# A change to a kernel

A Trainium2 kernel in Tile. Each change is traced through the code before it is run; then its result is given, and at the end why.

## The inputs

From the reference program:

~~~python
D_MODEL = 1024
BATCH = 1
SEQ = 256
DEPTH = 4
N_MIXERS = 3
EXPAND = 2
D_INNER = EXPAND * D_MODEL
CONF_KERNEL = 31
SHORT_KERNEL = 3
FOX_HEADS = 16
FOX_HEAD_DIM = D_INNER // FOX_HEADS
Q_BLOCK = 128
NORM_EPS = 1e-6
N_A = (DEPTH + 2) // 3
N_B = (DEPTH + 1) // 3
N_C = DEPTH // 3
DEPTH_2 = 1
HEAD_DIM = 64
REL_BUCKETS = 32
REL_MAX_DIST = 2048
A_HEADS = 8
A_IDX_HEADS = 4
A_IDX_DIM = 64
A_TOPK_MAX = 256
B_HEADS = 8
B_KV_HEADS = 2
B_GROUP = B_HEADS // B_KV_HEADS
B_CMP_LEN = 32
B_CMP_STRIDE = 16
B_SEL_LEN = 64
B_SEL_TOPK_MAX = 16
B_WINDOW = 512
B_Q_BLOCK = 64
C_GROUPS = ((128, 1), (512, 4), (2048, 16))
C_HEADS_PER_GROUP = 4
C_HEADS = C_HEADS_PER_GROUP * len(C_GROUPS)
C_PAD = 2048
REL_HEADS = A_HEADS + B_HEADS + C_HEADS
D_FF = ((8 * D_MODEL + 3 * 256 - 1) // (3 * 256)) * 256
IN_TOTAL = sum(IN_SIZES)
_gather_rows = jax.vmap(lambda a, i: a[i])
_drawn_inputs = setup_inputs
def setup_inputs(seed=0):
    out = dict(first_inputs(seed))
    for name, value in second_inputs(seed + 1).items():
        if name != "x":
            out[name + "_2"] = value
    return out
def setup_inputs(seed=0):
    import zlib
    import numpy as np
    out = dict(_drawn_inputs(seed))
    spreads = {}
    factors = {'a_conv_b': 3.17,
     'a_ln_b': 5.69,
     'b_q_norm': 3.242,
     'b_k_norm': 3.532,
     'qk_norm_g_2': 2.785}
    for name, (base, spread) in spreads.items():
        noise = np.random.default_rng([zlib.crc32(name.encode()), seed]).standard_normal(out[name].shape)
        drawn = base * np.exp(spread * noise) if base else spread * noise
        out[name] = jnp.asarray(drawn.astype(out[name].dtype))
    for name, factor in factors.items():
        out[name] = (out[name] * factor).astype(out[name].dtype)
    return out
~~~

## The kernel

This version passes the check below. Parts that the changes do not touch are left out, as marked.

~~~python
import math
from contextlib import ExitStack
import numpy as np
import concourse.bass as bass
import concourse.tile as tile
from concourse import mybir
from concourse._compat import with_exitstack
F32 = mybir.dt.float32
F32R = mybir.dt.float32r
I32 = mybir.dt.int32
AF = mybir.ActivationFunctionType
OP = mybir.AluOpType
AX = mybir.AxisListType
PSUM = bass.MemoryType.PSUM
DRAM = bass.MemoryType.DRAM
EPS = 1e-6
NEG = -1e30
TAPS = 31
SEG = 128 + TAPS - 1
def shape_constants():
    f8 = np.float64
    c = {}
# ... lines 23 to 72 left out
def tile_kernel(ctx, tc, I, C, out, upto=99):
    nc = tc.nc
    D, E, S = 1024, 2048, 256
    ctx.enter_context(tc.manual_schedule())
    def pool(name, stack=ctx, bufs=1, **kw):
        return stack.enter_context(tc.tile_pool(name=name, bufs=bufs, **kw))
# ... lines 79 to 84 left out
    def nm(s):
        cnt[0] += 1
        return f"{s}_{cnt[0]}"
    def acc(shape=None):
        return pacc.tile(shape or [128, 512], F32, name=nm("acc"), tag="acc", bufs=4)
    def aux(shape=None):
        return pacc.tile(shape or [128, 512], F32, name=nm("aux"), tag="aux", bufs=3)
    ohalf = [None, 0]
    def otile():
        if ohalf[1] == 0:
            ohalf[0] = pacc.tile([128, 2, 256], F32, name=nm("o"), tag="o", bufs=1)
        ohalf[1] ^= 1
        return ohalf[0][:, 1 - ohalf[1], :]
    mm = nc.tensor.matmul
    UNITS, AHEAD = 6, 3
    class Weights:
        def __init__(self):
            self.specs, self.units, self.first = [], [], []
            self.raw, self.split, self.early, self.aside = {}, {}, set(), set()
            self.nd = self.nh = self.ns = self.pos = 0
        def add(self, key, src, kt, n, split=True):
            i = len(self.specs)
            self.first.append(len(self.units))
            self.specs.append((key, src, kt, n))
            u = max(1, 1024 // n) if split else kt
            for k0 in range(0, kt, u):
                self.units.append((i, k0, min(kt, k0 + u), split))
        def loads(self, n):
            while self.nd < min(n, len(self.specs)):
                key, src, kt, n_ = self.specs[self.nd]
                t = wp.tile([128, 2048], F32, name=nm("wr"), tag="raw", bufs=3)
                t = t[:, :kt * n_].rearrange("p (k n) -> p k n", n=n_)
                for k0, k1 in ((0, kt),) if self.nd > 1 else ((0, kt // 2), (kt // 2, kt)):
                    nc.sync.dma_start(out=t[:, k0:k1], in_=src[128 * k0:128 * k1].rearrange("(k p) n -> p k n", p=128))
                self.raw[self.nd] = t
                self.nd += 1
        def _hi(self, j):
            i, k0, k1, sp = self.units[j]
            self.loads(i + 1)
            r = self.raw[i][:, k0:k1, :]
            if not sp:
                self.split[j] = (r, r)
                return
            n = self.specs[i][3]
            hi, lo = (wp.tile([128, 1024], F32R, name=nm(x), tag=x, bufs=UNITS)[:, :(k1 - k0) * n].rearrange(
                "p (k n) -> p k n", n=n) for x in ("whi", "wlo"))
            nc.scalar.activation(out=hi, in_=r, func=AF.Copy)
            self.split[j] = (hi, lo)
        def _lo(self, j):
            i, k0, k1, sp = self.units[j]
            if sp and j not in self.early:
                hi, lo = self.split[j]
                (nc.gpsimd if j in self.aside else nc.vector).tensor_tensor(lo, self.raw[i][:, k0:k1, :], hi.bitcast(F32), op=OP.subtract)
        def lo_aside(self, j):
            if j < len(self.units):
                self.aside.add(j)
                self._lo(j)
                self.early.add(j)
        def ahead(self, n, nh=None):
            total = len(self.units)
            n = min(n, total)
            nh = min(n + 1 if nh is None else nh, total)
            while self.ns < n or self.nh < nh:
                while self.nh < min(self.ns + 2, nh):
                    self._hi(self.nh)
                    self.nh += 1
                if self.ns < n:
                    self._lo(self.ns)
                    self.ns += 1
            self.loads(self.units[n - 1][0] + 3)
        def get(self, key, ahead=AHEAD):
            c = 0
            while self.pos < len(self.units) and self.specs[self.units[self.pos][0]][0] == key:
                j = self.pos
                i, k0, k1, _ = self.units[j]
                self.pos += 1
                self.ahead(*(ahead(c) if callable(ahead) else (j + 1 + ahead,)))
                c += 1
                yield k0, k1 - k0, *self.split.pop(j)
    W = Weights()
    def plan_in(name, w, c0, n):
        kt = 4 if n > 256 else 8
        for h in range(8 // kt):
            W.add(name, w[128 * kt * h:128 * kt * (h + 1), c0:c0 + n], kt, n)
    def plan_out(name, w, kt):
        for c in range(kt // 2):
            W.add(name, w[256 * c:256 * c + 256, :], 2, D)
    def plan_A(L, j):
        w = I["a_w_in"][j]
        for c in range(4):
            plan_in(f"{L}g{c}", w, E + 512 * c, 512)
            plan_in(f"{L}v{c}", w, 512 * c, 512)
        for c in range(4):
            plan_in(f"{L}z{c}", w, 2 * E + 512 * c, 512)
        plan_out(f"{L}o", I["a_w_out"][j], 16)
    def plan_B(L):
        w = I["b_w_in"][0]
        for c in range(4):
            for s, k in enumerate("qkvz"):
                plan_in(f"{L}{k}{c}", w, E * s + 512 * c, 512)
                if c == s == 0:
                    W.add(f"{L}f", w[:, 4 * E:4 * E + 16], 8, 16)
        plan_out(f"{L}o", I["b_w_out"][0], 16)
    def plan_C(L):
        w = I["c_w_in"][0]
        for c in range(4):
            for k, s in (("u", 0), ("c", 2), ("b", 1), ("z", 3)):
                plan_in(f"{L}{k}{c}", w, E * s + 512 * c, 512)
        plan_out(f"{L}o", I["c_w_out"][0], 16)
# ... lines 194 to 210 left out
    def plan_F():
        w = I["w_ffn_in_2"][0]
        for c in range(6):
            n = 512 if c < 5 else 256
            plan_in(f"fg{c}", w, 512 * c, n)
            plan_in(f"fu{c}", w, 2816 + 512 * c, n)
        plan_out("fo", I["w_ffn_out_2"][0], 22)
# ... lines 218 to 225 left out
    def advance(q):
        while q:
            try:
                next(q[0])
                return True
            except StopIteration:
                q.pop(0)
        return False
    def bg():
        if every[0]:
            for q in (lanes[1], lanes[2], lanes[0]):
                advance(q)
            return
        for _ in lanes:
            turn[0] = (turn[0] + 1) % len(lanes)
            if advance(lanes[turn[0]]):
                return
    def later(gen, lane=0):
        lanes[lane].append(gen)
    def bg_until(*names):
        while any(x.__name__ in names for q in lanes for x in q):
            bg()
    def bg_all():
        while any(lanes):
            bg()
    X = glob.tile([128, 2, D], F32, name="X")
    ident = glob.tile([128, 128], F32, name="ident")
    ones = glob.tile([128, 128], F32, name="ones")
    causal = glob.tile([128, 128], F32, name="causal")
    hnh = glob.tile([128, 8, S], F32R, name="hnh")
    hnl = glob.tile([128, 8, S], F32R, name="hnl")
    mhalf = glob.tile([128, 1], F32, name="mhalf")
    nc.vector.memset(mhalf, -0.5)
    def rsq(x, n, p=128, pooled=False):
        y = tiny.tile([128, n], F32, name=nm("y"), tag=f"rsy{n}", bufs=3 if n <= 16 else 1)[:p]
        t = tiny.tile([128, n], F32, name=nm("t"), tag=f"rst{n}", bufs=3 if n <= 16 else 1)[:p]
        if n == 1:
            nc.gpsimd.tensor_tensor(y, x, mhalf, op=OP.pow)
            h = tiny.tile([128, n], F32, name=nm("h"), tag="rsh", bufs=3)[:p]
# ... lines 265 to 267 left out
        for _ in range(1 if n == 1 else 3):
# ... lines 269 to 282 left out
    def mean_eps(ss, n, dim, p=128):
        x = tiny.tile([128, n], F32, name=nm("ms"), tag=f"ms{n}", bufs=3)[:p]
        nc.vector.tensor_scalar(x, ss, 1.0 / dim, EPS, op0=OP.mult, op1=OP.add)
        return x
    xsp = pool("xs")
    gbc = glob.tile([128, D], F32, name="gbc")
    def load_gain(src):
        nc.sync.dma_start(out=gbc, in_=bass.AP(tensor=src.tensor, offset=src.offset, ap=[[0, 128], [1, D]]))
    def scratch():
        return xsp.tile([128, 512], F32, name=nm("xs"), tag="xs", bufs=4)
    XS = {}
    def add_res(t, h, ps, gain, then=True):
        s = slice(512 * h, 512 * h + 512)
        nc.vector.tensor_tensor(X[:, t, s], X[:, t, s], ps, op=OP.add)
        if gain is not None:
            if then:
                square(t, h)
        else:
            nc.sync.dma_start(out=out[0, 128 * t:128 * t + 128, s], in_=X[:, t, s])
    SS = {}
    def square(t, h, pooled=True):
        if h == 0:
            SS[t] = tiny.tile([128, 3], F32, name=nm("ss"), tag="ss", bufs=2)
            XS[t] = [scratch() for _ in range(2)]
            if pooled:
                nc.gpsimd.tensor_tensor(XS[t][0], X[:, t, 0:512], gbc[:, 0:512], op=OP.mult)
        s = slice(512 * h, 512 * h + 512)
        nc.scalar.activation(out=aux(), in_=X[:, t, s], func=AF.Square, scale=D ** -0.5, accum_out=SS[t][:, h:h + 1])
    def norm1(t, pooled=True):
        ss = SS[t]
        nc.vector.tensor_scalar(ss[:, 2:3], ss[:, 0:1], EPS, ss[:, 1:2], op0=OP.add, op1=OP.add)
        r = rsq(ss[:, 2:3], 1)
        if pooled:
            nc.vector.tensor_scalar(XS[t][0], XS[t][0], r, None, op0=OP.mult)
        for h in range(pooled, 2):
            s = slice(512 * h, 512 * h + 512)
            nc.vector.scalar_tensor_tensor(XS[t][h], X[:, t, s], r, gbc[:, s], op0=OP.mult, op1=OP.mult)
    def split_to(hi, lo, src):
        nc.scalar.activation(out=hi, in_=src, func=AF.Copy)
        nc.vector.tensor_tensor(lo, src, hi.bitcast(F32), op=OP.subtract)
    def norm2(t):
        for h in range(2):
            ps = aux([128, 4, 128])
            for j in range(4):
                nc.tensor.transpose(ps[:, j, :], XS[t][h][:, 128 * j:128 * j + 128], ident)
            s = (slice(None), slice(4 * h, 4 * h + 4), slice(128 * t, 128 * t + 128))
            split_to(hnh[s], hnl[s], ps)
    def proj_tok(key, n, hook=None, kt=8):
        ps = [acc()[:, :n] for _ in range(2)]
        def part(t, u):
            ts = slice(128 * t, 128 * t + 128)
            k0, nk, hi, lo = u
            for i in range(nk):
                k = k0 + i
                mm(ps[t], hnh[:, k, ts], hi[:, i, :], start=k == 0, stop=False)
                mm(ps[t], hnh[:, k, ts], lo[:, i, :], start=False, stop=False)
                mm(ps[t], hnl[:, k, ts], hi[:, i, :], start=False, stop=k == kt - 1)
        if hook:
            held = []
# ... lines 342 to 357 left out
    def units(key, ahead=AHEAD):
        base, last = 0, -1
        for k0, nk, hi, lo in W.get(key, ahead):
            if k0 <= last:
                base += last + 1
            last = k0 + nk - 1
            yield base + k0, nk, hi, lo
    def feat_group(ps, u, rhs, ktot):
        k0, nk, whi, wlo = u
        for mi in range(whi.shape[2] // 128):
            o = ps[mi // 2][:, mi % 2, :]
            ms = slice(128 * mi, 128 * mi + 128)
            for i in range(nk):
                k = k0 + i
                hi, lo = rhs(k)
                mm(o, whi[:, i, ms], hi, start=k == 0 and mi % 2 == 0, stop=False, skip_group_check=True)
                mm(o, whi[:, i, ms], lo, start=False, stop=False, skip_group_check=True)
                mm(o, wlo[:, i, ms], hi, start=False, stop=k == ktot - 1, skip_group_check=True)
    def hn_rhs(k):
        return hnh[:, k, :], hnl[:, k, :]
    def proj_flip(key, n):
        pt = proj_tok(key, n, hook=lambda: norm2(1))
# ... lines 380 to 382 left out
        def finish():
            ps = [acc([128, 2, S]) for _ in range(n // 256)]
            for j in range(n // 128):
                for t in range(2):
                    nc.tensor.transpose(ps[j // 2][:, j % 2, 128 * t:128 * t + 128], xs[t][:, 128 * j:128 * j + 128],
                                        ident)
            return ps
        return finish
    def proj_feat(key, n, mid=None):
        ps = [acc([128, 2, S]) for _ in range(n // 256)]
        for i, u in enumerate(units(key)):
            feat_group(ps, u, hn_rhs, 8)
            if mid and i == 1:
                mid()
            bg()
        return ps
    def out_proj(key, kt, lhs, gain):
        ps = [[acc(), acc()] for _ in range(2)]
        if gain is not None:
            load_gain(gain)
        def part(t, h, u):
            ts = slice(128 * t, 128 * t + 128)
            k0, nk, whi, wlo = u
            hs = slice(512 * h, 512 * h + 512)
            for i in range(nk):
                k = k0 + i
                hi, lo = lhs(k)
                mm(ps[t][h], hi[:, ts], whi[:, i, hs], start=k == 0, stop=False)
                mm(ps[t][h], hi[:, ts], wlo[:, i, hs], start=False, stop=False)
                mm(ps[t][h], lo[:, ts], whi[:, i, hs], start=False, stop=k == kt - 1)
# ... lines 413 to 461 left out
    class Gated:
        def __init__(self, stack, bufs):
            self.pool = pool(nm("gt"), stack)
            self.bufs, self.t, self.done = bufs, {}, set()
        def get(self, i):
            if i not in self.t:
                self.t[i] = [self.pool.tile([128, 4, S], F32R, name=nm("g"), tag=f"g{x}", bufs=self.bufs)
                             for x in "hl"]
            return self.t[i]
        def put_hi(self, k, n, src):
            nc.scalar.activation(out=self.get(k // 4)[0][:, k % 4:k % 4 + n], in_=src, func=AF.Copy)
        def put(self, k, n, src):
            self.put_hi(k, n, src)
            self.put_lo(k, n, src)
        def put_lo(self, k, n, src):
            hi, lo = (x[:, k % 4:k % 4 + n] for x in self.get(k // 4))
            nc.vector.tensor_tensor(lo, src, hi.bitcast(F32), op=OP.subtract)
            self.done.update(range(k, k + n))
        def lhs(self, k):
            while k not in self.done:
                bg()
            hi, lo = self.t[k // 4]
            return hi[:, k % 4], lo[:, k % 4]
    def tanh_half(ps):
        t = scratch()
        if len(ps.shape) == 3:
            t = t.rearrange("p (a b) -> p a b", b=S)
        nc.scalar.activation(out=t, in_=ps, func=AF.Tanh, scale=0.5)
        return t
    def head_norm(srcs, nh, hd, p, dup=False):
        n = nh * hd
        ss = tiny.tile([128, 2, nh], F32, name=nm("hss"), tag=f"hss{nh}", bufs=2)
# ... lines 494 to 499 left out
        def finish(t):
            q = p.tile([128, 256], F32, name=nm("hn"), tag=f"hn{t}", bufs=1) if dup else scratch()
# ... lines 502 to 513 left out
    def q_flow(fin, dst, gains):
        yield
        src = fin(0)
        yield
        to_feat(src, 0, dst, gains)
        src = fin(1)
        yield
        to_feat(src, 1, dst, gains)
    def to_feat(src, t, dst, gains):
        m = dst.shape[1]
        ps = aux([128, 4, 128])
# ... lines 525 to 534 left out
    def logits_exp(q, k, b0, b1, p, ebufs, m=None, den=None):
        if m is None:
            m, den = (tiny.tile([128, 2], F32, name=nm(x), tag=x, bufs=5) for x in ("mx", "den"))
        nmx = tiny.tile([128, 2], F32, name=nm("nmx"), tag="nmx", bufs=5)
        L = aux()
        mm(L[:, 0:128], q[:, 0:128], k[:, 0:128], start=True, stop=True)
        mm(L[:, 128:384], q[:, 128:256], k, start=True, stop=True)
        e = p.tile([128, 384], F32, name=nm("e"), tag="e", bufs=ebufs)
# ... lines 543 to 550 left out
    def weigh(e, w):
        nc.vector.tensor_scalar(e[:, 0:128], e[:, 0:128], w[0], None, op0=OP.mult)
        nc.vector.tensor_scalar(e[:, 128:384], e[:, 128:384], w[1], None, op0=OP.mult)
    def flip(e, p, bufs=2):
        ps = aux()
        for j in range(3):
            nc.tensor.transpose(ps[:, 128 * j:128 * j + 128], e[:, 128 * j:128 * j + 128], ident)
        pT = p.tile([128, 384], F32, name=nm("pT"), tag="pT", bufs=bufs)
        nc.scalar.activation(out=pT, in_=ps[:, :384], func=AF.Copy)
        return pT
    def pv(*heads, first, last):
        for o, v0, v1, pT in heads:
            mm(o, v0, pT[:, 0:256], start=first, stop=False, skip_group_check=True)
        for o, v0, v1, pT in heads:
            mm(o[:, 128:256], v1, pT[:, 256:384], start=False, stop=last, skip_group_check=True)
    class Conv:
        def __init__(self, j, side):
            self.stack = ExitStack()
            p = pool(nm("fc"), self.stack, side=side)
            self.Fh = p.tile([128, 256], F32R, name=nm("Fh"))
            self.Fl = p.tile([128, 256], F32R, name=nm("Fl"))
            self.Ai = p.tile([128, 2, SEG], F32, name=nm("Ai"))
            self.Wf = p.tile([128, 2, E], F32, name=nm("Wf"))
# ... lines 574 to 576 left out
            self.fr = self.sp.tile([128, 256], F32, name=nm("fr"))
            self.gr = self.sp.tile([96, 256], F32, name=nm("gr"))
            self.cr = self.sp.tile([96, E], F32, name=nm("cr"))
            nc.gpsimd.memset(self.cr, 0.0)
            for b in range(3):
                nc.gpsimd.dma_start(out=self.cr[32 * b:32 * b + TAPS, :], in_=I["a_conv_w"][j])
            nc.gpsimd.dma_start(out=self.gr, in_=C["gtap"])
            nc.gpsimd.dma_start(out=self.fr, in_=C["fmain"])
            nc.gpsimd.dma_start(out=self.Ai, in_=C["finv"].rearrange("r p t -> p r t"))
        def taps(self):
            yield
            yield
            gs = self.sp.tile([96, 256], F32R, name=nm("gs"))
            nc.scalar.activation(out=gs, in_=self.gr, func=AF.Copy)
            nc.vector.tensor_tensor(gs[64:96], self.gr[64:96], gs[64:96].bitcast(F32), op=OP.subtract)
            split_to(self.Fh, self.Fl, self.fr)
            css = []
            for c in range(4):
                cs = self.sp.tile([96, 512], F32R, name=nm("cs"), tag="cs", bufs=4)
                cr = self.cr[:, 512 * c:512 * c + 512]
                nc.scalar.activation(out=cs, in_=cr, func=AF.Copy)
                nc.vector.tensor_tensor(cs[32:64], cr[32:64], cs[32:64].bitcast(F32), op=OP.subtract)
                css.append(cs)
            yield
            for c in range(4):
                for r in range(2):
                    ps = aux()
                    mm(ps, gs[:, 128 * r:128 * r + 128], css[c], start=True, stop=True)
                    o = self.Wf[:, r, 512 * c:512 * c + 512]
                    if r:
                        nc.vector.tensor_copy(o, ps)
                    else:
                        nc.scalar.activation(out=o, in_=ps, func=AF.Copy)
                yield
            self.setup.close()
    def layer_A(L, j, next_gain, cv):
        lay = ExitStack()
        yp = pool(L + "y", lay)
        Y = yp.tile([128, 16, S], F32, name=nm("Y"))
        S12 = yp.tile([128, 2, 2, S], F32, name=nm("S12"))
        vec = yp.tile([128, 3, 16], F32, name=nm("vec"))
        for i, k in enumerate(("a_conv_b", "a_ln_g", "a_ln_b")):
            nc.gpsimd.dma_start(out=vec[:, i, :], in_=I[k][j].rearrange("(c p) -> p c", p=128))
        fft = ExitStack()
        fp = pool(L + "ft", fft)
        Fh, Fl, Ai, Wf = cv.Fh, cv.Fl, cv.Ai, cv.Wf
        def conv(c, u):
            def fwd(b):
                uh, ul = u[b]
                res = []
                for r in range(2):
                    ps = aux()
                    rs = slice(128 * r, 128 * r + 128)
                    for i, (a, x) in enumerate(((Fh, uh), (Fh, ul), (Fl, uh))):
                        mm(ps, a[:, rs], x, start=i == 0, stop=i == 2)
                    m = fp.tile([128, 512], F32, name=nm("m"), tag="m", bufs=4)
                    nc.vector.tensor_tensor(m, ps, Wf[:, r, 512 * c:512 * c + 512], op=OP.mult)
                    res.append(m)
                return res
# ... lines 636 to 640 left out
            def sums():
                for ct in todo:
                    y = Y[:, ct:ct + 2, :]
                    if ct == 0:
                        nc.vector.tensor_copy(S12[:, 0], y)
                        nc.scalar.activation(out=S12[:, 1], in_=y, func=AF.Square)
                    else:
                        nc.vector.tensor_tensor(S12[:, 0], S12[:, 0], y, op=OP.add)
                        sq = fp.tile([128, 2, S], F32, name=nm("sq"), tag="sq", bufs=2)
                        nc.scalar.activation(out=sq, in_=y, func=AF.Square)
                        nc.vector.tensor_tensor(S12[:, 1], S12[:, 1], sq, op=OP.add)
                todo.clear()
            for q in range(2):
                ps = aux([128, 2, S])
                for i in range(2):
                    cs_ = slice(256 * q + 128 * i, 256 * q + 128 * i + 128)
                    for b, m, n in ((0, m0, SEG), (1, m1, 128)):
                        for r in range(2):
                            mm(ps[:, i, 128 * b:128 * b + n], m[r][:, cs_], Ai[:, r, 0:n],
                               start=i == 0 and b == 0 and r == 0, stop=r == 1, skip_group_check=True)
                ct = 4 * c + 2 * q
                sums()
                for i in range(2):
                    nc.scalar.activation(out=Y[:, ct + i, :], in_=ps[:, i, :], func=AF.Identity,
                                         bias=vec[:, 0, ct + i:ct + i + 1])
                todo.append(ct)
                yield
            sums()
        for c in range(4):
            ps = proj_tok(f"{L}g{c}", 512, hook=(lambda: norm2(1)) if c == 0 else None)
            th = [tanh_half(p) for i, p in enumerate(ps)]
            ps = proj_tok(f"{L}v{c}", 512)
            u = [[fp.tile([128, 512], F32R, name=nm(x), tag=x, bufs=4) for x in ("uh", "ul")] for _ in range(2)]
            for t in range(2):
                nc.vector.scalar_tensor_tensor(th[t], th[t], 1.0, ps[t], op0=OP.add, op1=OP.mult)
                nc.scalar.activation(out=u[t][0], in_=th[t], func=AF.Copy)
            for t in range(2):
                nc.vector.tensor_tensor(u[t][1], th[t], u[t][0].bitcast(F32), op=OP.subtract)
            later(conv(c, u))
        st = {}
        def ln_stats():
            sp_ = st["pool"]
            ps = aux([128, 2, S])
            for i in range(2):
                for h in range(2):
                    mm(ps[:, i, :], ones, S12[:, i, h, :], start=i == 0 and h == 0, stop=h == 1,
                       skip_group_check=True)
            mu = sp_.tile([128, S], F32, name=nm("mu"))
            va = sp_.tile([128, S], F32, name=nm("va"))
            nc.scalar.activation(out=mu, in_=ps[:, 0, :], func=AF.Copy, scale=1.0 / E)
            nc.scalar.activation(out=va, in_=mu, func=AF.Square)
            nc.vector.scalar_tensor_tensor(va, ps[:, 1, :], 1.0 / E, va, op0=OP.mult, op1=OP.subtract)
            nc.vector.tensor_scalar(va, va, 0.0, EPS, op0=OP.max, op1=OP.add)
            st["mu"], st["rs"] = mu, rsq(va, S)
            yield
        def ln_apply():
# ... lines 697 to 724 left out
        for c in range(4):
            ps = proj_feat(f"{L}z{c}", 512)
            if c == 0:
# ... lines 728 to 732 left out
                SZ = st["sz"] = lnp.tile([128, 16, S], F32, name=nm("SZ"))
# ... lines 734 to 742 left out
    def layer_B(L, next_gain):
# ... lines 744 to 746 left out
        fb = bp.tile([16, 1], F32, name=nm("fb"))
        nc.gpsimd.dma_start(out=fb, in_=I["b_f_bias"].rearrange("o h -> h o"))
        qg = bp.tile([128, 2], F32, name=nm("qg"))
        for i, k in enumerate(("b_q_norm", "b_k_norm")):
            nc.gpsimd.dma_start(out=qg[:, i:i + 1], in_=I[k][0].rearrange("(p o) -> p o", o=1))
        cd = dram.tile([16, S], F32, name=nm("cd"))
        ct = bp.tile([128, 2, 16], F32, name=nm("ct"))
        gated = Gated(lay, 4)
        def forget():
# ... lines 756 to 761 left out
            fx, fa, cT = (bp.tile([16, S], F32, name=nm("fx")) for _ in range(3))
# ... lines 763 to 779 left out
        CB = {}
        def load_cb(g):
            cb = CB[g] = bp.tile([128, 4, S], F32, name=nm("cb"), tag="cb", bufs=2)
            nc.gpsimd.dma_start(out=cb, in_=bass.AP(tensor=cd.tensor, offset=cd.offset + 4 * g * S,
                                                    ap=[[0, 128], [S, 4], [1, S]]))
        def heads(g, qT, kT, v, sz):
            cb = CB.pop(g)
            ex, fl = {}, {}
            for step in range(4 + 3):
                h = step - 1
                if 0 <= h < 4:
                    e, den = ex[h]
                    rd = tiny.tile([128, 2], F32, name=nm("rd"), tag="rd", bufs=4)
                    nc.vector.reciprocal(rd, den)
                    weigh(e, (rd[:, 0:1], rd[:, 1:2]))
                if step < 4:
                    h, hh = step, 4 * g + step
                    b = bp.tile([128, 384], F32, name=nm("bias"), tag="bias", bufs=2)
# ... lines 798 to 805 left out
                if 0 <= h < 4:
# ... lines 807 to 809 left out
                    go = bp.tile([128, S], F32, name=nm("go"), tag="go", bufs=2)
# ... lines 811 to 821 left out
        for g in range(4):
            qk = []
            for i, k in enumerate("qk"):
# ... lines 825 to 831 left out
                dst = bp.tile([128, 4, S], F32, name=nm(k + "T"), tag=k + "T", bufs=2)
                g_ = qg[:, i:i + 1]
                later(q_flow(fin, dst, [g_] * 4), 1)
                qk.append(dst)
            ps = proj_tok(f"{L}v{g}", 512)
            v = bp.tile([128, 2, 512], F32, name=nm("v"), tag="v", bufs=2)
# ... lines 838 to 841 left out
            sz = bp.tile([128, 4, S], F32, name=nm("sz"), tag="sz", bufs=1)
            for i, p in enumerate(ps):
                th = tanh_half(p)
                nc.vector.scalar_tensor_tensor(sz[:, 2 * i:2 * i + 2, :], th, 1.0, p, op0=OP.add, op1=OP.mult)
            bg_until("q_flow")
            later(heads(g, qk[0], qk[1], v, sz))
        every[0] = False
        out_proj(f"{L}o", 16, gated.lhs, next_gain)
        lay.close()
    def layer_C(L, next_gain, cv):
# ... lines 852 to 854 left out
        cw = cp.tile([128, 3, 16], F32, name=nm("cw"))
        for k in range(3):
            nc.gpsimd.dma_start(out=cw[:, k, :], in_=I["c_conv_w"][0, k].rearrange("(c p) -> p c", p=128))
        cu = [cp.tile([128, 4, S + 2], F32, name=nm("cu")) for _ in range(2)]
        for t in cu:
            nc.vector.memset(t[:, :, 0:2], 0.0)
        for c in range(4):
            cuc = cu[c % 2]
            u = cp.tile([128, 4, S], F32, name=nm("u"), tag="u", bufs=1)
            def copy_u():
                for i, p in enumerate(pu()):
                    nc.scalar.activation(out=u[:, 2 * i:2 * i + 2, :], in_=p, func=AF.Copy)
            if c == 0:
                pu = proj_flip(f"{L}u{c}", 512)
            else:
                ps = proj_feat(f"{L}u{c}", 512)
                pu = lambda: ps
                copy_u()
            if c == 1 and cv:
                later(cv.taps(), 1)
            ps = proj_feat(f"{L}c{c}", 512, copy_u if c == 0 else None)
            for i, p in enumerate(ps):
                nc.vector.tensor_tensor(cuc[:, 2 * i:2 * i + 2, 2:], p, u[:, 2 * i:2 * i + 2, :], op=OP.mult)
            y = cp.tile([128, 4, S], F32, name=nm("y"), tag="y", bufs=1)
            for k in (2, 1, 0):
                for i in range(4):
                    w = cw[:, k, 4 * c + i:4 * c + i + 1]
                    src = cuc[:, i, k:k + S]
                    if k == 2:
# ... lines 884 to 886 left out
            ps = proj_feat(f"{L}b{c}", 512)
            for i, p in enumerate(ps):
                nc.vector.tensor_tensor(y[:, 2 * i:2 * i + 2, :], p, y[:, 2 * i:2 * i + 2, :], op=OP.mult)
            ps = proj_feat(f"{L}z{c}", 512)
            for i, p in enumerate(ps):
                th = tanh_half(p)
                nc.vector.scalar_tensor_tensor(th, th, 1.0, p, op0=OP.add, op1=OP.mult)
# ... lines 894 to 898 left out
    relrow = dram.tile([28, 32, 384], F32, name="relrow")
    def bias_rows():
        st = ExitStack()
        bp = pool("br", st)
        oh = bp.tile([32, 384], F32, name="oh")
        rb = bp.tile([32, 28], F32, name="rb")
        bm = bp.tile([28, 384], F32, name="bm")
# ... lines 906 to 908 left out
        for _ in range(12):
            yield
        ps = aux()[:28, :384]
        mm(ps, rb, oh, start=True, stop=True)
        nc.vector.tensor_tensor(bm, bm, ps, op=OP.add)
        nc.gpsimd.dma_start(out=relrow, in_=bm[:, None, :].to_broadcast([28, 32, 384]))
        yield
        st.close()
    def layer_2(L, next_gain):
# ... lines 918 to 922 left out
        early_p = pool("two_e", early)
        late_p, mix_p, om_p = [None], [None], [None]
        EB, PB = 6, 5
        def tl(shape, tag, bufs=1, dt=F32, p=None):
            return (p or tp).tile(shape, dt, name=nm(tag), tag=tag, bufs=bufs)
# ... lines 928 to 934 left out
        wc = tl([128, 32, 64], "wc", p=early_p)
        idd = tl([64, 128], "idd", p=early_p)
        bias = {}
        def load_bias(i, p, bufs, eng):
            b = bias[i] = tl([128, 4, 256], "bias", bufs, p=p)
            for a in range(4):
                eng.dma_start(out=b[32 * a:32 * a + 32], in_=bass.AP(
                    tensor=relrow.tensor, offset=relrow.offset + 4 * i * 32 * 384 + 127 - 32 * a,
                    ap=[[383, 32], [32 * 384, 4], [1, 256]]))
        def bias_of(h):
            b = bias[h // 4][:, h % 4, :]
            return b[:, 128:256], b
        OT = {}
        def ot(br, j):
            if (br, j) not in OT:
                if br == "m":
                    OT[br, j] = [tl([128, 2, S], f"om{x}", 4, F32R, om_p[0]) for x in "hl"]
                else:
                    OT[br, j] = [tl([128, 2, S], f"ot{br}{x}", 1 if br == "c" else 2, F32R,
                                    tp if br == "a" else mix_p[0]) for x in "hl"]
            return OT[br, j]
        def put_o(br, pair, src):
            hi, lo = ot(br, pair // 2)
            i = slice(pair % 2, pair % 2 + 1)
            split_to(hi[:, i], lo[:, i], src)
        def ot_rhs(br):
            return lambda k: (OT[br, k // 2][0][:, k % 2], OT[br, k // 2][1][:, k % 2])
        def half(e):
            return slice(64 * e, 64 * e + 64)
        def inverse(den, w=None):
            rd = tiny.tile([128, 2], F32, name=nm("rd"), tag="rd", bufs=4)
            nc.vector.reciprocal(rd, den)
            if w is not None:
                nc.vector.tensor_tensor(rd, rd, w, op=OP.mult)
            return rd[:, 0:1], rd[:, 1:2]
        ps = proj_tok("c1", 452, hook=lambda: norm2(1))
# ... lines 971 to 993 left out
        def index():
# ... lines 995 to 1016 left out
            for r in range(8):
                for t, s in enumerate((slice(0, 128), slice(128, 384))):
                    m8 = tiny.tile([128, 8], F32, name=nm("m8"), tag=f"m8{t}", bufs=2)
# ... lines 1020 to 1025 left out
        ps = proj_tok("c0", 512)
        aqT = tl([128, 4, S], "aqT", p=sparse_p)
        gain = gq[:, 0:1]
        later(q_flow(head_norm(ps, 8, 64, tp), aqT, [gain] * 4), 1)
        def dsa():
            ex, fl = {}, {}
            o = None
            for step in range(8 + 3):
# ... lines 1034 to 1046 left out
                if h < 8:
# ... lines 1048 to 1050 left out
                    nc.vector.tensor_tensor(bs[:, 128:384], b1, sel[:, 128:384], op=OP.add)
                    e = half(h % 2)
                    x, m, den = logits_exp(aqT[e, h // 2, :], akT[e, 0, :], bs[:, 0:128], bs[:, 128:384],
                                           tp, EB)
# ... lines 1055 to 1058 left out
        ps3 = proj_tok("c3", 512)
        later(dsa())
        kcd = [tl([128, 2, 2, 2, 64], f"kcd{i}", p=early_p) for i in range(2)]
        vs = tl([128, 2, 128], "vs")
        fin = head_norm([p[:, 256:384] for p in ps3], 2, 64, tp, dup=True)
# ... lines 1064 to 1069 left out
        gain3 = gk[:, 3:4]
        later(q_flow(fin, ksT, [gain3] * 2), 1)
        kcT = tl([128, 2, 15], "kcT")
        vcb = tl([128, 4, 128], "vcb")
        def shifted(dst, ps, n, t0):
            nc.scalar.activation(out=dst[0:64, ..., t0:t0 + n], in_=ps[0:64], func=AF.Copy)
            a = 1 if t0 == 0 else 0
            nc.vector.tensor_copy(dst[64:128, ..., t0 + a - 1:t0 + n - 1], ps[64:128, ..., a:n])
        def compress():
            yield
            kc2 = [tl([128, 3, 256], f"kc2{i}", p=early_p) for i in range(2)]
            for s in range(2):
                nc.gpsimd.tensor_copy(idd[:, 64 * s:64 * s + 64], ident[0:64, 0:64])
            for i in range(2):
                nc.gpsimd.memset(kc2[i][:, 2, :], 0.0)
                for t in range(2):
                    pt = aux([128, 2, 128])
                    for g in range(2):
                        nc.tensor.transpose(pt[:, g, :], kcd[t][:, i, g].rearrange("p w d -> p (w d)"), ident)
                    shifted(kc2[i][:, 0:2, :], pt, 128, 128 * t)
                pt = aux()[:, :32]
                nc.tensor.transpose(pt, posd[:, i].rearrange("p w d -> p (w d)"), ident[0:32, 0:32])
                shifted(kc2[i][:, 2, :], pt, 32, 0)
                yield
            cbs = []
            for i in range(2):
                pc = aux()[:64, :45]
                for j in range(16):
                    mm(pc.rearrange("p (g n) -> p g n", g=3), wc[:, 16 * i + j, :], kc2[i][:, :, 2 * j:2 * j + 225:16],
                       start=j == 0, stop=j == 15)
                cr = tl([64, 45], "cr", 2, p=early_p)
                nc.vector.tensor_copy(cr, pc)
                cb = tl([64, 30], "cb", 2, p=early_p)
                nc.vector.tensor_scalar(cb, cr[:, 0:30], cr[:, 30:31], None, op0=OP.add)
                cbs.append(cb)
                yield
            ck, cv_ = cbs
            sq = tl([64, 30], "csq", p=early_p)
            nc.scalar.activation(out=sq, in_=ck, func=AF.Square)
            vt = tl([30, 64], "vt", p=early_p)
            pt = aux()[:30, :64]
            nc.tensor.transpose(pt, cv_, ident[0:64, 0:64])
            nc.vector.tensor_copy(vt, pt)
            yield
            pq = aux()[:64, :30]
            mm(pq, ones[0:64, 0:64], sq, start=True, stop=True)
            pb = aux()
            for h in range(8):
                mm(pb[:, 64 * h:64 * h + 64], csel[:, h // 4, 112 - 16 * h:240 - 16 * h], vt, start=True, stop=True)
            nc.scalar.activation(out=vcb.rearrange("p a b -> p (a b)"), in_=pb, func=AF.Copy)
            r = rsq(mean_eps(pq, 30, 64, p=64), 30, p=64, pooled=True)
            yield
            nc.vector.tensor_tensor(ck, ck, r, op=OP.mult)
            yield
            pd = aux()[:, :30]
            mm(pd, idd, ck, start=True, stop=True)
            nc.scalar.activation(out=kcT, in_=pd.rearrange("p (g n) -> p g n", g=2), func=AF.Copy, scale=gk[:, 3:4])
            early.close()
            late_p[0] = pool("two_l", late)
            yield
        later(compress(), 2)
        ps = proj_tok("c2", 512)
        bqT = tl([128, 4, S], "bqT")
        gain2 = gq[:, 2:3]
        later(q_flow(head_norm(ps, 8, 64, tp), bqT, [gain2] * 4), 1)
        ps = proj_tok("c4", 280)
        vw = tl([128, 2, 128], "vw")
        gate = tl([128, 2, 24], "gate")
        kwT = tl([128, 2, S], "kwT")
        pcT = tl([128, S], "pcT")
        later(q_flow(head_norm([p[:, 0:128] for p in ps], 2, 64, tp, dup=True), kwT, [gain3] * 2), 1)
        for t in range(2):
            nc.scalar.activation(out=gate[:, t, :], in_=ps[t][:, 256:280], func=AF.Tanh, scale=0.5)
# ... lines 1143 to 1145 left out
        def cmp_attn():
            yield
            ls, ms, ds = [], [], []
            for t in range(2):
                Lc = [aux()[:, :64].rearrange("p (h n) -> p h n", n=16) for _ in range(2)]
                for h in range(8):
                    e = half(h % 2)
                    mm(Lc[h % 2][:, h // 2, 0:15], bqT[e, h // 2, 128 * t:128 * t + 128], kcT[e, h // 4, :],
                       start=True, stop=True)
                l = tl([128, 8, 16], "lc", 2)
# ... lines 1156 to 1159 left out
                m = tiny.tile([128, 8], F32, name=nm("cm"), tag="cm", bufs=2)
                den = tiny.tile([128, 8], F32, name=nm("cden"), tag="cden", bufs=2)
# ... lines 1162 to 1229 left out
        cv = tl([128, 2, 768], "cv", p=late_p[0])
# ... lines 1231 to 1234 left out
        def dilated():
            ex, fl, mt = {}, {}, {}
            o = None
            for step in range(12 + 5):
                if step % 3 == 0 and step:
                    i = step // 3 - 1
                    if i < 4:
                        m3, d3, a3 = mt.pop(i)
                        mm_ = tiny.tile([128, 2], F32, name=nm("mm"), tag="mm", bufs=2)
# ... lines 1244 to 1268 left out
                if u < 12:
                    i, g = u // 3, u % 3
                    if g == 0:
                        mt[i] = [tiny.tile([128, 3, 2], F32, name=nm(x), tag=x, bufs=2) for x in ("m3", "d3", "a3")]
# ... lines 1273 to 1281 left out
        for br, after in (("a", "dsa"), ("b", "nsa"), ("c", "dilated")):
            th = {}
            for key in ORDER2[ORDER2.index(f"m{br}0"):][:4]:
# ... lines 1285 to 1299 left out
                for m, t, p in zip(ms, th[half_], py):
                    nc.vector.scalar_tensor_tensor(m if br == "a" else t, t, 1.0, p, op0=OP.add, op1=OP.mult)
                for i, (m, t) in enumerate(zip(ms, th[half_])):
                    if br != "a":
                        nc.vector.tensor_tensor(m, m, t, op=OP.add)
                    if br == "c":
                        nc.scalar.activation(out=ot("m", 2 * half_ + i)[0], in_=m, func=AF.Copy, scale=0.5)
                for i, m in enumerate(ms):
                    if br == "c":
                        hi, lo = ot("m", 2 * half_ + i)
# ... lines 1310 to 1313 left out
    def layer_F(L, next_gain):
# ... lines 1315 to 1317 left out
        for c in range(6):
            n = 512 if c < 5 else 256
            fin = proj_flip("fg0", n) if c == 0 else None
            sg = fp.tile([128, 4, S], F32, name=nm("sg"), tag="sg", bufs=2)
            def silu(ps):
                for i, p in enumerate(ps):
                    th = tanh_half(p)
                    nc.vector.scalar_tensor_tensor(sg[:, 2 * i:2 * i + 2, :], th, 1.0, p, op0=OP.add, op1=OP.mult)
            if c:
                silu(proj_feat(f"fg{c}", n))
            ps = proj_feat(f"fu{c}", n, None if c else lambda: silu(fin()))
            for i, p in enumerate(ps):
                g = sg[:, 2 * i:2 * i + 2, :]
                nc.vector.scalar_tensor_tensor(g, g, 0.5, p, op0=OP.mult, op1=OP.mult)
                gated.put(4 * c + 2 * i, 2, g)
        out_proj("fo", 22, gated.lhs, next_gain)
        lay.close()
    gains = {"A0": I["a_norm"][0], "B": I["b_norm"][0], "C": I["c_norm"][0], "A1": I["a_norm"][1],
             "2": I["norm1_g_2"][0], "F": I["norm2_g_2"][0]}
    nc.vector.memset(ones, 1.0)
    nc.sync.dma_start(out=X[:, 0, :], in_=I["x"][0, 0:128, :])
    nc.scalar.dma_start(out=ident, in_=C["ident"])
    load_gain(gains[layers[0]])
    W.loads(1)
    nc.sync.dma_start(out=X[:, 1, :], in_=I["x"][0, 128:256, :])
    W.loads(3)
    for h in range(2):
        square(0, h, False)
    norm1(0, False)
    W.ahead(1, 1)
    norm2(0)
    W.ahead(2, 3)
    for h in range(2):
        square(1, h)
    W.ahead(3, 4)
    norm1(1)
    nc.gpsimd.dma_start(out=causal, in_=C["causal"])
    cv = Conv(0, "right")
    later(cv.taps(), 1)
    for i, L in enumerate(layers):
        nxt = gains[layers[i + 1]] if i + 1 < len(layers) else None
        if L in ("A0", "A1"):
            layer_A(L, int(L[1]), nxt, cv)
        elif L == "B":
            layer_B(L, nxt)
        elif L == "C":
            if "2" in layers:
                later(bias_rows(), 2)
            cv = Conv(1, "right")
            layer_C(L, nxt, cv)
        elif L == "2":
            layer_2(L, nxt)
        else:
            layer_F(L, nxt)
_INS = ['x', 'a_norm', 'a_w_in', 'a_conv_w', 'a_conv_b', 'a_ln_g', 'a_ln_b', 'a_w_out', 'b_norm', 'b_w_in',
# ... lines 1373 to 1375 left out
_OUTS = [((1, 256, 1024), 'float32')]
def kernel(**inputs):
# ... lines 1378 to 1383 left out
    arrays, I, C = {}, {}, {}
    for name in _INS:
        a = _np.ascontiguousarray(inputs[name])
        arrays[f"in_{name}_dram"] = a
        I[name] = nc.dram_tensor(f"in_{name}_dram", a.shape, _mybir.dt.from_np(a.dtype), kind="ExternalInput").ap()
    for name, a in shape_constants().items():
        arrays[f"const_{name}_dram"] = a
        C[name] = nc.dram_tensor(f"const_{name}_dram", a.shape, _mybir.dt.from_np(a.dtype),
                                 kind="ExternalInput").ap()
    out = nc.dram_tensor("out_0_dram", _OUTS[0][0], _mybir.dt.float32, kind="ExternalOutput").ap()
# ... lines 1394 to 1398 left out
~~~

## The check

Each version is built for the chip and then run in the instruction-level simulator with its race detector on. The run must end, and the outputs must be finite and agree with the reference within bounds. A version can fail by a data race, a semaphore race, a deadlock, NaN or inf, wrong values, a read of memory that it has not written, or a refusal by the build. The simulator fills memory that was never written with NaN and refuses most reads of bytes that still belong to an earlier tile. Tile gives a tile its slot at its first write; tiles of one tag take their slots in the order in which the code first writes them, while other ready work may be reordered; a deadlock over slots is found when the kernel is built. The race detector takes semaphore waits and drains, with what follows from them, as order. Queue order serves between TensorE's matmuls and transposes, except in the row-tile case below; on another engine it does not order a compute instruction's write after an earlier compute instruction's read, whatever the distance. It also counts as data races, when nothing orders them, two engines on one PSUM bank and 32-partition quadrant, reads included; two matmuls from different row tiles of one tiling mode into one bank and quadrant; and two Pool instructions in which different Q7 cores both read or both write the same 16 partitions, the cores being counted from each operand's start partition. A wait on an engine's compute instruction covers its earlier compute instructions. Most reads of SBUF or PSUM bytes last written under another tensor's name are refused, padding included.

## Change 1, to the kernel above

~~~diff
--- before.py
+++ after.py
@@ -293,6 +293,12 @@
     XS = {}
     def add_res(t, h, ps, gain, then=True):
         s = slice(512 * h, 512 * h + 512)
+        if gain is None and t == h == 1:
+            for i, eng in enumerate((nc.sync, nc.scalar)):
+                s = slice(512 + 256 * i, 768 + 256 * i)
+                nc.vector.tensor_tensor(X[:, t, s], X[:, t, s], ps[:, 256 * i:256 * i + 256], op=OP.add)
+                eng.dma_start(out=out[0, 128:256, s], in_=X[:, t, s])
+            return
         nc.vector.tensor_tensor(X[:, t, s], X[:, t, s], ps, op=OP.add)
         if gain is not None:
             if then:
@@ -583,9 +589,9 @@
             nc.gpsimd.dma_start(out=self.gr, in_=C["gtap"])
             nc.gpsimd.dma_start(out=self.fr, in_=C["fmain"])
             nc.gpsimd.dma_start(out=self.Ai, in_=C["finv"].rearrange("r p t -> p r t"))
-        def taps(self):
-            yield
-            yield
+        def taps(self, wait):
+            for _ in range(wait):
+                yield
             gs = self.sp.tile([96, 256], F32R, name=nm("gs"))
             nc.scalar.activation(out=gs, in_=self.gr, func=AF.Copy)
             nc.vector.tensor_tensor(gs[64:96], self.gr[64:96], gs[64:96].bitcast(F32), op=OP.subtract)
@@ -681,10 +687,9 @@
         def ln_stats():
             sp_ = st["pool"]
             ps = aux([128, 2, S])
+            nc.vector.tensor_tensor(S12[:, :, 0], S12[:, :, 0], S12[:, :, 1], op=OP.add)
             for i in range(2):
-                for h in range(2):
-                    mm(ps[:, i, :], ones, S12[:, i, h, :], start=i == 0 and h == 0, stop=h == 1,
-                       skip_group_check=True)
+                mm(ps[:, i, :], ones, S12[:, i, 0, :], start=True, stop=True)
             mu = sp_.tile([128, S], F32, name=nm("mu"))
             va = sp_.tile([128, S], F32, name=nm("va"))
             nc.scalar.activation(out=mu, in_=ps[:, 0, :], func=AF.Copy, scale=1.0 / E)
@@ -871,7 +876,7 @@
                 pu = lambda: ps
                 copy_u()
             if c == 1 and cv:
-                later(cv.taps(), 1)
+                later(cv.taps(8), 1)
             ps = proj_feat(f"{L}c{c}", 512, copy_u if c == 0 else None)
             for i, p in enumerate(ps):
                 nc.vector.tensor_tensor(cuc[:, 2 * i:2 * i + 2, 2:], p, u[:, 2 * i:2 * i + 2, :], op=OP.mult)
@@ -1091,24 +1096,24 @@
                 nc.tensor.transpose(pt, posd[:, i].rearrange("p w d -> p (w d)"), ident[0:32, 0:32])
                 shifted(kc2[i][:, 2, :], pt, 32, 0)
                 yield
-            cbs = []
-            for i in range(2):
-                pc = aux()[:64, :45]
-                for j in range(16):
-                    mm(pc.rearrange("p (g n) -> p g n", g=3), wc[:, 16 * i + j, :], kc2[i][:, :, 2 * j:2 * j + 225:16],
-                       start=j == 0, stop=j == 15)
-                cr = tl([64, 45], "cr", 2, p=early_p)
-                nc.vector.tensor_copy(cr, pc)
-                cb = tl([64, 30], "cb", 2, p=early_p)
-                nc.vector.tensor_scalar(cb, cr[:, 0:30], cr[:, 30:31], None, op0=OP.add)
-                cbs.append(cb)
-                yield
-            ck, cv_ = cbs
+            pc = aux()[:, :45]
+            for j in range(16):
+                for i in range(2):
+                    mm(pc[half(i), :].rearrange("p (g n) -> p g n", g=3), wc[:, 16 * i + j, :],
+                       kc2[i][:, :, 2 * j:2 * j + 225:16], start=j == 0, stop=j == 15, skip_group_check=True)
+                if j == 7:
+                    yield
+            cr = tl([128, 45], "cr", p=early_p)
+            nc.vector.tensor_copy(cr, pc)
+            cb = tl([128, 30], "cb", p=early_p)
+            nc.vector.tensor_scalar(cb, cr[:, 0:30], cr[:, 30:31], None, op0=OP.add)
+            ck, cv_ = cb[0:64, :], cb[64:128, :]
+            yield
             sq = tl([64, 30], "csq", p=early_p)
             nc.scalar.activation(out=sq, in_=ck, func=AF.Square)
             vt = tl([30, 64], "vt", p=early_p)
             pt = aux()[:30, :64]
-            nc.tensor.transpose(pt, cv_, ident[0:64, 0:64])
+            nc.tensor.transpose(pt, cv_, ident[64:128, 64:128])
             nc.vector.tensor_copy(vt, pt)
             yield
             pq = aux()[:64, :30]
@@ -1335,7 +1340,8 @@
     gains = {"A0": I["a_norm"][0], "B": I["b_norm"][0], "C": I["c_norm"][0], "A1": I["a_norm"][1],
              "2": I["norm1_g_2"][0], "F": I["norm2_g_2"][0]}
     nc.vector.memset(ones, 1.0)
-    nc.sync.dma_start(out=X[:, 0, :], in_=I["x"][0, 0:128, :])
+    for h in range(2):
+        nc.sync.dma_start(out=X[:, 0, 512 * h:512 * h + 512], in_=I["x"][0, 0:128, 512 * h:512 * h + 512])
     nc.scalar.dma_start(out=ident, in_=C["ident"])
     load_gain(gains[layers[0]])
     W.loads(1)
@@ -1353,7 +1359,7 @@
     norm1(1)
     nc.gpsimd.dma_start(out=causal, in_=C["causal"])
     cv = Conv(0, "right")
-    later(cv.taps(), 1)
+    later(cv.taps(2), 1)
     for i, L in enumerate(layers):
         nxt = gains[layers[i + 1]] if i + 1 < len(layers) else None
         if L in ("A0", "A1"):
~~~

### Trace

1. The hunks in order.
 - `add_res`: for `gain is None and t == h == 1`, the residual add and output DMA split into two 256-column halves, stored from `nc.sync` and `nc.scalar`.
 - `taps(self, wait)`: the number of leading yields becomes an argument.
 - `ln_stats`: a VectorE add folds `S12[:, :, 1]` into `S12[:, :, 0]`; two matmuls replace four, each with `start=True`, in one PSUM bank of tag `aux`.
 - `layer_C`: `cv.taps(8)`.
 - `compress`: two 64-row accumulation groups share one `aux` tile `pc`, on partitions 0-63 and 64-127; `cr` and `cb` become 128-row single tiles; the transpose reads `cb[64:128]` with `ident[64:128, 64:128]`.
 - Start: the load of `X[:, 0, :]` splits into two DMAs.
 - `cv.taps(2)` for the first Conv.

2. `add_res`. For i=0, s = 512..768 and ps columns 0..256; for i=1, s = 768..1024 and ps columns 256..512. Both adds are on VectorE in place, and each DMA reads only its half. `out[0, 128:256, s]` equals the earlier `128*t:128*t+128` rows with t=1. The halves cover 512..1024 exactly. The two DMA destinations are disjoint. Does a caller pass a ps with another shape? `ps[t][h]` is `acc()`, [128,512]; the call itself is in an unprinted part of `out_proj`. The scalar queue is one that may issue DMAs, as `nc.scalar.dma_start(out=ident...)` already does. Tile makes the semaphores. Closed.

3. `taps`. `wait=2` reproduces two yields. Both printed callers pass an argument. With 8 yields in layer C, on lane 1: the generator must write each slice of `cv.Wf` before layer A1 reads it; finishing before layer A1 is enough. After c=1, layer C has `proj_feat` c1, b1, z1, then four each for c=2 and c=3, each calling `bg()` per unit. A `plan_in` of 512 columns has 2 specs of kt=4; u = max(1, 1024//512)=2, so 4 units per projection. From c1 on there are 3+4+4 = 11 projections, 44 `bg()` calls, plus `out_proj`. `bg()` turns over lanes; an empty lane is skipped, so lane 1 advances at least once in three calls: at least 14 advances. `taps` needs 8+1+4 advances and a last one for `setup.close()`, which runs after the fourth yield of the c loop: 8 yields, then one after css, then four, then the end: 14 resumptions. `out_proj` has more `bg()` calls in unprinted lines. If Wf were read late by Python order, the matmul would be read-before-write.

4. Correction on margin in step 3. Is lane 0 busy in layer C? No printed `later` in layer C uses lane 0, though lines 894 to 898 are unseen. `bias_rows` is on lane 2 with 12 yields plus 1, so it takes at most 14 advances. With two lanes, 44 calls serve both: 14 + 14 = 28. Even with lane 0 occupied, about 14 go to lane 1, and `out_proj` with kt 16 has 8 specs of kt=2, more units with background room. Pool closing order for `setup` relative to other pools is a stack matter: `self.setup` comes from unseen lines 574 to 576; `br`, opened by `bias_rows` on the default side, opens between. `bias_rows` opens on default side before its first yield, and closes later. At wait=2 versus 8, `taps` closes later; `setup` may sit on the same side as `br` or layer C's `cp`. Where `self.sp` sits is not printed. The Conv for C is created after `later(bias_rows())`, but the generator body runs only at the first `bg()`, after Conv and `cp` have opened. `cp` closes with the layer; `taps` ends at the latest around the last projection, by the count. The likely side for `setup` is unresolved, but a change of close order with `br` arises only if both share it: `br` needs 14 advances from c=0, well before `taps`, which is registered at c=1 and needs 14 of its own. With the old wait it needed 8; with either wait it ends after `br`. A stack opened first (Conv) and closed last is the nested order. Closed on the printed lines.

5. `ln_stats`. S12 is [128,2,2,S], index (stat, half, S). `S12[:, :, 0]` is [128,2,256], strides 512. The add writes in place over in0 with identical element addresses, reads in1 disjoint. Both inputs start at partition 0, so one quadrant. S12 is fp32, two SBUF inputs; result legal. Is the accumulation complete? `ln_stats` reads S12 after the `sums()` of the convs, as before; the matmuls read under Tile deps, after the add. Is S12 read again? Only in `sums`, next layer's S12 is a new tile.

6. PSUM there. `mm(ps[:, 0, :], start=True)` then `mm(ps[:, 1, :], start=True)` are in one bank (2×256×4 = 2048 bytes). The Trainium skill on PSUM says `first_mm` clears the bank's written bits, not data. Group 0 is one matmul and is complete before group 1's start, so no later accumulation depends on its bits, and its data stays. Reads of `ps[:,0]` and `ps[:,1]` return sums. ones is 128×128, K=128. Closed.

7. `compress` matmuls. The output `pc[half(i)]` starts at partition 0 or 64; lhsT `wc[:, 16i+j, :]` is [128,64], so K=128 and M=64: column tiles at 0 and 64, with one full row tile. Do the groups clash in bits? Each `start` at j=0 clears its bank × the quadrants it writes: partitions 0-63 are quadrants 0-1, partitions 64-127 quadrants 2-3. The skill's PSUM page says groups in different quadrants of one bank are independent. Order at j=0: i=0 start, i=1 start, each clearing only its own. Later matmuls accumulate 45 columns. The row tile is the same for both (all 128 rows), so the different-row-tile hazard does not apply; column tiles may share a bank with disjoint partitions.

8. Shapes. `pc[half(i), :]` is [64,45], rearranged to [64,3,15]; rhs `2j:2j+225:16` gives 15 columns, j=15: 30..255, inside 256. `half` is defined in `layer_2` before `compress`. `pc` is held across the yield at j == 7: other lanes may then take `aux` with bufs=3. Could slot allocation deadlock? `aux` tiles first written in code order; a tile taken meanwhile waits for a release by an older one. `pc` needs only PE matmuls on ready `kc2` and `wc`, then a VectorE copy. PE in code order: other generators' `aux` tiles written between take the other two slots; a third one, if both are still held, would wait for a release, and `pc`'s own release needs its second half of matmuls, which comes later in PE order.

9. Can three aux allocations come between? One yield of lane 2 spans one step on lane 0, which is still in `index` here, and one of `q_flow` (lane 1). `every[0]` also advances lanes 1, 2, 0 once each. Of the printed code, a `dsa` step would make up to two `aux` tiles (`logits_exp`'s L and `flip`'s ps) and `to_feat` makes one, so three at most from those two lanes even if lane 0 were already in `dsa`. Each is read out by an instruction of its own generator: `flip` ends with its ScalarE copy and needs nothing from `pc`. Slots are given from free ones at the first write, so a tile after L or `flip` can reuse a slot already released while `pc` holds one. A strict rotation of slots could instead tie the third tile to `pc`, whose later matmuls follow on the PE queue. The Trainium skill speaks of slot allocation from the free pool, not of a rotation; parts of `dsa` and `to_feat` are unseen. This stays a possible deadlock, not a shown one.

10. `cr`, `cb`. `pc` is `aux()[:, :45]`, all 128 partitions written by the two groups; `cr` copies [128,45], all columns written: no unwritten bytes. The copy waits on the last PE matmul, and that wait covers earlier ones. `cb` takes `cr[:, 30:31]` as a per-partition scalar: the k bias for rows 0-63, the v bias for rows 64-127. All start at partition 0.

11. Transpose. `cv_` is [64,30] at partitions 64-127; `ident[64:128, 64:128]` is the identity block, same start partition, so the row tile is 64. The output `pt` is [30,64] in its own `aux` bank, so no other row tile's write shares a live bank; an earlier tenant is ordered by its readout. `ck` is at partitions 0-63 with `r` of p=64 and `idd` [64,128]: matching. The in-place `ck` multiply touches rows 0-63 only.

12. X load. Two DMAs cover 0..512 and 512..1024; `square(0, h)` and `norm1` read by halves after them under Tile deps. The gain follows on sync. Complete.

13. Weighing. Values, PSUM bits and operands close. The riskiest new access is `pc` on two column tiles, closed by the quadrant separation of `half(i)`. The remaining doubt is `pc` held across the yield with three `aux` slots, which would show as a build-time deadlock. The forecast is a pass.

Verdict before the run: it passes the check (chance of passing: 77 in 100).

### Result

The version passed the check.

## Why change 1 passed

A near version read memory that it had not written, or went out of bounds:

~~~text
RuntimeError: Attempt to read data for sbuf tensor Wf_35_171 (id: 41) accessed memory that's uninitialized
~~~

From that version to this one:

~~~diff
--- before.py
+++ after.py
@@ -590,6 +590,6 @@
             nc.gpsimd.dma_start(out=self.fr, in_=C["fmain"])
             nc.gpsimd.dma_start(out=self.Ai, in_=C["finv"].rearrange("r p t -> p r t"))
-        def taps(self):
-            for _ in range(3):
+        def taps(self, wait):
+            for _ in range(wait):
                 yield
             gs = self.sp.tile([96, 256], F32R, name=nm("gs"))
@@ -877,5 +877,5 @@
                 copy_u()
             if c == 1 and cv:
-                later(cv.taps(), 1)
+                later(cv.taps(8), 1)
             ps = proj_feat(f"{L}c{c}", 512, copy_u if c == 0 else None)
             for i, p in enumerate(ps):
@@ -1360,5 +1360,5 @@
     nc.gpsimd.dma_start(out=causal, in_=C["causal"])
     cv = Conv(0, "right")
-    later(cv.taps(), 1)
+    later(cv.taps(2), 1)
     for i, L in enumerate(layers):
         nxt = gains[layers[i + 1]] if i + 1 < len(layers) else None
~~~

The place most easily broken is the first Conv's `Wf`. `taps` runs on lane 1 and writes `self.Wf[:, r, 512 * c:512 * c + 512]`. `conv` reads that slice in `nc.vector.tensor_tensor(m, ps, Wf[...], op=OP.mult)`. Python generator order decides which comes first in the program, and Tile can only order a read after a write that has already been traced.

With two leading yields, the third resumption makes the splits and the fourth writes the c=0 slice. With `range(3)`, that write moves to the fifth resumption.

The near version did this and was refused: `Wf_35_171 ... uninitialized`. The name counter stands at only 35, which places the tensor in the first Conv, created before any layer ran. The passing version's `later(cv.taps(2), 1)` restores the two yields of the kernel that passed, so the write comes before the read. Which `bg()` call resumes `conv` first lies in left-out lines of `proj_tok`; that the third yield pushed the write past the read is read from the message and the differing lines.

The rule, that a read traced before its write gets no protection, comes from the message and the code. The pass says nothing about the chip.

The trace in hindsight. The forecast was right. Step 3 decided it with "`wait=2` reproduces two yields", but did not ask what a third yield would do to the first Conv; its counting went to the second Conv. One sentence there is false: "If Wf were read late by Python order, the matmul would be read-before-write". `Wf` is read by a VectorE multiply, and the danger is a read that comes early. The counts hold: 11 projections of 4 units give 44 `bg()` calls, and 8+1+4 yields end at resumption 14. The doubt in steps 8 and 9 about `pc` and the three `aux` slots is settled: the build found no deadlock. Steps 2, 3, 4 and 9 leaned partly on left-out lines.

To carry over. When a change alters how many times a background generator yields before writing a buffer, count resumptions up to the first write and compare with the first resumption of the generator that reads it, for each place it is started.
